# A change to a kernel

A Trainium2 kernel in Tile. Each change is traced through the code before it is run; then its result is given, and at the end why.

## The inputs

From the reference program:

~~~python
D_MODEL = 1024
BATCH = 1
SEQ = 256
DEPTH = 1
ATTN_HEADS = 6
ATTN_HEAD_DIM = 64
ATTN_WIDTH = ATTN_HEADS * ATTN_HEAD_DIM
MOBA_BLOCK = 256
MOBA_TOPK = 3
MOBA_QUERY_CHUNK = 64
SSD_HEADS = 6
SSD_HEAD_DIM = 64
SSD_WIDTH = SSD_HEADS * SSD_HEAD_DIM
SSD_GROUPS = 2
SSD_STATE = 128
SSD_CONV = 4
SSD_CHUNK = 128
XBC_WIDTH = SSD_WIDTH + 2 * SSD_GROUPS * SSD_STATE
POOL_WINDOWS = (2, 4, 8, 16)
POOL_GROUPS = len(POOL_WINDOWS)
POOL_GROUP_DIM = 64
POOL_WIDTH = POOL_GROUPS * POOL_GROUP_DIM
MIX_WIDTH = ATTN_WIDTH + SSD_WIDTH + POOL_WIDTH
IN_PROJ_WIDTH = 3 * ATTN_WIDTH + SSD_WIDTH + XBC_WIDTH + SSD_HEADS + POOL_WIDTH
FFN_HIDDEN = ((8 * D_MODEL // 3 + 255) // 256) * 256
NORM_EPS = 1e-6
NEG_INF = -1e30
CTX_LEN = 256
GRID_W = 64
N_HEADS = 8
HEAD_DIM = 64
D_ATTN = N_HEADS * 2 * HEAD_DIM
D_HYENA = D_MODEL
SHORT_CONV = 3
FILTER_EMB = 33
FILTER_ORDER = 64
DECAY_TARGET = 1e-2
FAST_DECAY_PCT = 0.3
SLOW_DECAY_PCT = 1.5
D_FF = 2816
ROPE_THETA = 10000.0
def setup_inputs(seed=0):
    out = dict(first_inputs(seed))
    for name, value in second_inputs(seed + 1).items():
        if name != "x":
            out[name + "_2"] = value
    return out
def setup_inputs(seed=0):
    import zlib
    import numpy as np
    out = dict(_drawn_inputs(seed))
    spreads = {}
    factors = {'conv_b': 3.688,
     'b_ada_2': 3.528,
     'norm_g_2': 4.758,
     'hy_conv_b_2': 8.0,
     'filt_b1_2': 6.502,
     'filt_b2_2': 5.885,
     'filt_b3_2': 4.794,
     'filt_freq_2': 8.0,
     'lambda_k1_2': 8.0,
     'subln_g_2': 8.0}
    for name, (base, spread) in spreads.items():
        noise = np.random.default_rng([zlib.crc32(name.encode()), seed]).standard_normal(out[name].shape)
        drawn = base * np.exp(spread * noise) if base else spread * noise
        out[name] = jnp.asarray(drawn.astype(out[name].dtype))
    for name, factor in factors.items():
        out[name] = (out[name] * factor).astype(out[name].dtype)
    return out
~~~

## The kernel

This version passes the check below. Parts that the changes do not touch are left out, as marked.

~~~python
import math
from contextlib import ExitStack
import numpy as np
import concourse.bass as bass
import concourse.tile as tile
import concourse.bacc as bacc
from concourse import mybir
from concourse.bass_utils import run_bass_kernel_spmd
F32 = mybir.dt.float32
F32R = mybir.dt.float32r
I32 = mybir.dt.int32
AF = mybir.ActivationFunctionType
OP = mybir.AluOpType
AX = mybir.AxisListType
T = 256
DM = 1024
HID1 = 2816
HID2 = 2816
# ... lines 19 to 25 left out
def groups_of(npairs, per):
    out = []
    i = 0
    while i < npairs:
        n = min(per, npairs - i)
        out.append((i, n))
# ... lines 32 to 40 left out
PARAMS = Cols()
for _name, _n in (("norm_ffn", 8), ("norm_g", 48), ("b_ada", 72),
# ... lines 43 to 49 left out
def rows(v):
    v = np.asarray(v).reshape(1, -1)
    return np.broadcast_to(v, (128, v.shape[1]))
def pad128(v):
    out = np.zeros((128, 1), np.float32)
    out[:v.shape[0], 0] = v
    return out
def kblocks(w):
    k, n = w.shape
    return w.reshape(k // 128, 128, n).transpose(1, 0, 2)
def chunked(w, width=CHUNK):
    k, n = w.shape
    return np.ascontiguousarray(
        w.reshape(k // 128, 128, n // width, width).transpose(2, 1, 0, 3))
def wide(w):
    k, n = w.shape
    return np.ascontiguousarray(
        w.reshape(2, k // 256, 128, n // 512, 512).transpose(3, 0, 2, 1, 4))
def down_groups(w, groups):
    return np.concatenate([wide(w[p0 * 256:(p0 + n) * 256]).reshape(-1) for p0, n in groups])
CAT_ORDER = (4, 5, 6, 7, 3, 0, 1, 2)
GRP1 = groups_of(HID1 // 256, 4)
GRP2 = groups_of(HID2 // 256, 4)
def const_tables():
# ... lines 74 to 83 left out
    for g, w in enumerate((2, 4, 8, 16)):
# ... lines 85 to 122 left out
    lo = math.log(1e-2) / 1.5
    hi = math.log(1e-2) / 0.3
    sd = np.arange(DM - 1, dtype=f32) / f32(DM - 1)
    deltas = np.concatenate([f32(lo) * (f32(1) - sd) + f32(hi) * sd, [f32(hi)]]).astype(f32)
    arg = (-tl[:, None] * np.abs(deltas)[None, :]).astype(f32)
    dec = np.exp(arg.astype(np.float64)).astype(f32)
    t["decay"] = dec[even_odd].reshape(2, 128, DM).transpose(1, 0, 2)
    return {k: np.ascontiguousarray(v.astype(np.float32)) for k, v in t.items()}
def prep(i):
    a = {}
    g = {k: np.asarray(v) for k, v in i.items()}
    a["x"] = g["x"].reshape(2, 128, DM)
    a["ctx"] = g["ctx_2"].reshape(2, 128, DM)
    a["gmix"] = np.ascontiguousarray(cols(g["norm_mix"]))
    a["gfin"] = g["norm_final"].reshape(1, DM)
    p = {
        "norm_ffn": cols(g["norm_ffn"]),
# ... lines 140 to 161 left out
    a["w_out"] = wide(g["w_out"][0].reshape(8, 128, DM)[list(CAT_ORDER)].reshape(DM, DM))
    a["w_gu"] = chunked(g["w_gate_up"][0])
    a["w_dn"] = down_groups(g["w_down"][0], GRP1)
    a["w_ada"] = np.ascontiguousarray(g["w_ada_2"][0].T.reshape(72, 128, DM))
    for s in range(2):
        a[f"w_fi{s}"] = chunked(g["w_ff_in_2"][0, s])
        a[f"w_fo{s}"] = down_groups(g["w_ff_out_2"][0, s], GRP2)
# ... lines 169 to 175 left out
    a["fw4"] = np.ascontiguousarray(np.concatenate([g["filt_w4_2"][0][:, :DM], g["filt_w4_2"][0][:, DM:]], axis=0))
    a.update(const_tables())
    return a
def body(ctx, tc, A, out, dbg=None):
    nc = tc.nc
    V, S, P, PE = nc.vector, nc.scalar, nc.gpsimd, nc.tensor
    dbg = dbg or {}
    cst = ctx.enter_context(tc.tile_pool(name="cst", bufs=1))
    wp = ctx.enter_context(tc.tile_pool(name="wp", bufs=1))
# ... lines 185 to 188 left out
    def view(t, shape):
        n = 1
        for d_ in shape[1:]:
            n *= d_
        v = t[0:shape[0], 0:n]
        if len(shape) == 3:
            v = v.rearrange("p (a b) -> p a b", a=shape[1])
        elif len(shape) == 4:
            v = v.rearrange("p (a b c) -> p a b c", a=shape[1], b=shape[2])
        elif len(shape) == 5:
            v = v.rearrange("p (a b c d) -> p a b c d", a=shape[1], b=shape[2], c=shape[3])
        return v
    def new(pool, cap, shape, dt, name, tag, bufs):
        return view(pool.tile([128, cap], dt, name=name, tag=tag, bufs=bufs), shape)
    def s8(name, shape, dt=F32):
        return new(big, 2048, shape, dt, name, "s8", NB8)
    def t2(name, shape, dt=F32):
# ... lines 206 to 213 stand in the diff
        return new(tmp, 16, shape, F32, name, "tiny", 16)
    def mm_ps(name, shape):
        return new(psp, 512, shape, F32, name, "mm", 4)
    def sm_ps(name, shape):
        return new(psp, 512, shape, F32, name, "sm", 4)
    def show(name, ap):
        if name in dbg:
            nc.sync.dma_start(dbg[name], ap)
    def f(ap):
        return ap.bitcast(F32)
    x = s8("x", [128, 2, DM])
    ident = cst.tile([128, 128], F32, name="ident")
    prm = cst.tile([128, PARAMS.n], F32, name="prm")
    gmix = cst.tile([128, 8], F32, name="gmix")
    for tb in range(2):
# ... lines 229 to 233 left out
    def pc(name, j=0, n=1):
        o, _ = PARAMS.at[name]
        return prm[:, o + j:o + j + n]
    ones = cst.tile([128, 128], F32, name="ones")
    V.memset(ones, 1.0)
    def split(src, hi, lo, eng=None):
        S.copy(hi, src)
        (eng or V).tensor_tensor(lo, src, f(hi), op=OP.subtract)
    def chunk(src, kb, w, eng=None, parts=2, apart=False):
        raw = new(wp, 2048, [128, kb, w], F32, "raw", "raw", 3)
        h0 = (kb + 1) // 2
        halves_ = ((0, h0), (h0, kb))
        if parts == 2:
            nc.sync.dma_start(raw, src)
        else:
            for a, b in halves_:
                nc.sync.dma_start(raw[:, a:b], src[:, a:b])
        his, los = [], []
        for (a, b), eng in zip(halves_, eng if isinstance(eng, tuple) else (eng, eng)):
            if not apart:
                hi = new(wp, 1024, [128, b - a, w], F32R, "whi", "whi", 4)
                lo = new(wp, 1024, [128, b - a, w], F32R, "wlo", "wlo", 4)
            elif a == 0:
                whole = [s8("wbig", [128, kb, w], F32R) for _ in range(2)]
            if apart:
                hi, lo = (t[:, a:b] for t in whole)
            n = 2 * (b - a) // parts
            for c in range(0, b - a, n):
                split(raw[:, a + c:a + c + n], hi[:, c:c + n], lo[:, c:c + n], eng)
            his.append(hi)
            los.append(lo)
        def get(k, c0, c1):
            i, kk = (0, k) if k < h0 else (1, k - h0)
            return his[i][:, kk, c0:c1], los[i][:, kk, c0:c1]
        return get
    def flat(name, off, kb, w=CHUNK):
        src = A[name]
# ... lines 271 to 274 left out
        PE.matmul(ps, wh, xh, start=first, stop=False)
        PE.matmul(ps, wh, xl, start=False, stop=False)
        return PE.matmul(ps, wl, xh, start=False, stop=last)
    def fm_block(ps, get, c0, hh, hl, ks):
        for n, k in enumerate(ks):
            mm = mm3(ps, get(k, c0, c0 + 128), (hh(k), hl(k)), n == 0, n == len(ks) - 1)
        return mm
    def fm_pair(items, hh, hl, ks):
        for n, k in enumerate(ks):
            for ps, get, c0 in items:
                mm3(ps, get(k, c0, c0 + 128), (hh(k), hl(k)), n == 0, n == len(ks) - 1)
    def tm_block(ps, get, w, hh, hl, tb, ks):
        t0 = tb * 128
        for n, k in enumerate(ks):
            wh, wl = get(k, 0, w)
            xh, xl = hh(k)[:, t0:t0 + 128], hl(k)[:, t0:t0 + 128]
            PE.matmul(ps, xh, wh, start=n == 0, stop=False)
            PE.matmul(ps, xh, wl, start=False, stop=False)
            PE.matmul(ps, xl, wh, start=False, stop=n == len(ks) - 1)
    def wide_part(ps, get, hh, hl, tb, k0, n, first, last):
        t0 = tb * 128
        for i in range(n):
            wh, wl = get(i, 0, 512)
            xh, xl = hh(k0 + i)[:, t0:t0 + 128], hl(k0 + i)[:, t0:t0 + 128]
# ... lines 299 to 301 left out
    def kb_of(t):
        return lambda k: t[:, k, :]
    def rsqrt(y, m, n):
# ... lines 305 to 308 left out
        for _ in range(3):
# ... lines 310 to 312 left out
    def sumsq(dst, src, eng=None):
        n = src.shape[-1]
        jk = new(tmp, 512, [128, n], F32, "jq", "t2", 6) if n <= 512 else wada("jq", [128, n])
        if eng is V:
# ... lines 317 to 319 left out
    def rstd(parts, scale=None):
        k = parts.shape[1]
        m = tiny("m", [128, k])
        mh = tiny("mh", [128, k])
        y = tiny("y", [128, k])
        h = tiny("h", [128, k])
        col = [slice(j, j + 1) for j in range(k)]
        if scale is None:
            for j, c in enumerate(col):
                V.tensor_scalar(m[:, c], parts[:, j, 0:1], parts[:, j, 1:2], EPS * DM, op0=OP.add, op1=OP.add)
        else:
            for j, c in enumerate(col):
                V.tensor_scalar(m[:, c], parts[:, j, 0:1], parts[:, j, 1:2], scale[:, c], op0=OP.add, op1=OP.mult)
            for j, c in enumerate(col):
                V.tensor_scalar(m[:, c], m[:, c], scale[:, c], EPS * DM, op0=OP.mult, op1=OP.add)
        V.tensor_scalar(y.bitcast(I32), m.bitcast(I32), -0.5, 1597463007.0 + 5 * 2 ** 23, op0=OP.mult, op1=OP.add)
        V.tensor_scalar(mh, m, -0.5 / DM, None, op0=OP.mult)
        for _ in range(3):
            for c in col:
                V.scalar_tensor_tensor(h[:, c], y[:, c], y[:, c], mh[:, c], op0=OP.mult, op1=OP.mult)
            for c in col:
                V.scalar_tensor_tensor(y[:, c], h[:, c], 1.5, y[:, c], op0=OP.add, op1=OP.mult)
        return y
    def by_token(src, r, share=()):
        xn = s8("xn", [128, 2, DM])
        for tb in range(2):
            for c in range(2):
                cs = slice(c * 512, c * 512 + 512)
                if tb == 1 and c in share:
                    V.tensor_scalar(xn[:, tb, cs], src[:, tb, cs], r[tb], None, op0=OP.mult)
                else:
# ... lines 351 to 358 stand in the diff
                V.tensor_scalar(xn[:, cs], src[:, cs], r, None, op0=OP.mult)
            else:
                S.activation(xn[:, cs], src[:, cs], AF.Copy, scale=r)
        return xn
    def halves(r):
        return [r[:, tb:tb + 1] for tb in range(2)]
    def turn(src, p, ps=None, tbs=(0, 1)):
        if ps is None:
            ps = sm_ps("tr", [128, 2, T])
        for i in range(2):
            b = 2 * p + i
            for tb in tbs:
                PE.transpose(ps[:, i, tb * 128:tb * 128 + 128], src[:, tb, b * 128:b * 128 + 128], ident)
        return ps
    def scaled(ps, p, gcol, shift, hi, lo):
        if shift is None:
            for i in range(2):
                S.activation(hi(2 * p + i), ps[:, i], AF.Copy, scale=gcol(2 * p + i))
                V.scalar_tensor_tensor(lo(2 * p + i), ps[:, i], gcol(2 * p + i), f(hi(2 * p + i)),
                                       op0=OP.mult, op1=OP.subtract)
            return
        t = t2("nt", [128, 2, T])
        for i in range(2):
            b = 2 * p + i
            S.activation(t[:, i], ps[:, i], AF.Identity, bias=shift(b), scale=gcol(b))
            V.tensor_copy(hi(b), t[:, i])
            V.tensor_tensor(lo(b), t[:, i], f(hi(b)), op=OP.subtract)
# ... lines 386 to 412 stand in the diff
        nc.sync.dma_start(dst, bass.AP(tensor=grows.tensor, offset=grows.offset + i * DM, ap=[[0, 128], [1, DM]]))
    def bcast_tok(r):
        ps = sm_ps("rb", [128, T])
        for j in range(2):
            b = t1("rbc", [128, 128])
            V.tensor_copy(b, r[:, j:j + 1].to_broadcast([128, 128]))
            PE.matmul(ps[:, j * 128:j * 128 + 128], b, ident, start=True, stop=True)
        return ps
    def pair_new(nm):
        return s8(nm + "h", [128, 8, T], F32R), s8(nm + "l", [128, 8, T], F32R)
    def wada(name, shape):
        return new(tmp, DM, shape, F32, name, "wada", 3)
    hh, hl = pair_new("hx")
    K8 = list(range(8))
    HH, HL = kb_of(hh), kb_of(hl)
    get0 = chunk(A["w_in"][0], 8, 256, parts=4)
# ... lines 429 to 431 left out
    for tb in range(2):
        for c in range(2):
            sumsq(sq0[:, tb, c:c + 1], x[:, tb, c * 512:c * 512 + 512], V if tb else None)
    r0 = rstd(sq0)
# ... lines 436 to 438 left out
    cc = s8("cc", [128, 2, DM])
    mod = cst.tile([128, 72], F32, name="mod")
    modc = cst.tile([128, 40], F32, name="modc")
    def ada(j0, j1):
        for c in range(j0, j1):
            w = wada("wada", [128, DM])
            nc.sync.dma_start(w, A["w_ada"][c])
            if c < 40:
                jk = wada("jk", [128, DM])
                V.scalar_tensor_tensor(jk, w, 1.0, cc[:, 1], op0=OP.mult, op1=OP.mult, accum_out=modc[:, c:c + 1])
            V.scalar_tensor_tensor(w, w, 1.0, cc[:, 0], op0=OP.mult, op1=OP.mult, accum_out=mod[:, c:c + 1])
    kscr = nc.dram_tensor("kscr", [128, 4, DM], F32, kind="Internal").ap()
    fs = cst.tile([128, 8], F32, name="fsum")
    def hyena_filter():
# ... lines 453 to 464 left out
        for l in range(3):
# ... lines 466 to 470 left out
            V.tensor_scalar(y, ps, pc(("fb1", "fb2", "fb3")[l])[0:M_], pc("ffreq")[0:M_], op0=OP.add, op1=OP.mult)
            n = t1("fn", [M_, T])
            V.tensor_scalar(n, y, 1.0 / (2 * math.pi), MAGIC, op0=OP.mult, op1=OP.add)
            V.tensor_scalar(n, n, MAGIC, None, op0=OP.subtract)
# ... lines 475 to 481 left out
        fwt = s8("fwt", [128, 2048])
        fw4 = fwt[:, 0:DM]
        tf = fwt[:, DM:DM + 512].rearrange("p (a b) -> p a b", a=4)
# ... lines 485 to 487 left out
        for hf in range(2):
            cs = slice(hf * 512, hf * 512 + 512)
            fsd = s8("fsd", [128, 2, 2, 512])
            fab = []
            for tb in range(2):
                dec = t2("dec", [128, 512])
# ... lines 494 to 498 left out
                a = t2("fa", [128, 512])
# ... lines 500 to 504 left out
                V.tensor_tensor(fsd[:, 1, tb], a, dec, op=OP.subtract)
# ... lines 506 to 508 left out
                fab.append(a)
# ... lines 510 to 518 left out
            fsds.append(fsd)
            yield
        for hf, fsd in enumerate(fsds):
            cs = slice(hf * 512, hf * 512 + 512)
            for i in range(2):
                parts = []
                for par in (i, 1 - i):
                    ps = sm_ps("ks", [128, 512])
                    PE.matmul(ps, tf[:, 2 * par + i], fsd[:, i, par], start=True, stop=True)
                    kt = t2("kt", [128, 512])
                    S.copy(kt, ps)
                    parts.append(kt)
                ks = t2("kt", [128, 512])
                P.tensor_tensor(ks, parts[0], parts[1], op=OP.add)
                P.tensor_tensor(parts[0], parts[0], parts[1], op=OP.subtract)
                for m, k_ in enumerate((ks, parts[0])):
                    nc.sync.dma_start(kscr[:, 2 * i + m, cs], k_)
                yield
    filt = hyena_filter()
    next(filt)
    xc = s8("xc", [128, 7, T])
    qk1 = s8("qk1", [128, 6, T])
    vz1 = s8("vz1", [128, 6 * T])
    v1 = vz1[:, 0:768].rearrange("p (b c) -> p b c", b=2)
    z1 = vz1[:, 768:1536].rearrange("p (b c) -> p b c", b=3)
    plm = s8("plm", [128, 3, 2, 16 + T])
# ... lines 545 to 547 left out
    def evac_win(ps, items):
        for j, (nm, i) in enumerate(items):
            src = ps[j]
            if nm == "xbc":
# ... lines 552 to 555 left out
                S.activation(t, src, AF.Identity, bias=pc("conv_b", i), scale=pc("conv_w", 3 * 7 + i))
                for k in range(3):
                    d = 3 - k
                    V.scalar_tensor_tensor(t[:, d:], src[:, :T - d], pc("conv_w", k * 7 + i), t[:, d:],
                                           op0=OP.mult, op1=OP.add)
                S.activation(xc[:, i], t, AF.Silu)
            elif nm == "q":
                V.scalar_tensor_tensor(qk1[:, i], src, 0.125, rb0, op0=OP.mult, op1=OP.mult)
            elif nm == "k":
                V.tensor_tensor(qk1[:, 3 + i], src, rb0, op=OP.mult)
            elif nm == "p":
# ... lines 567 to 571 left out
    def win_chunk(c):
        get = chunk(A["w_in"][c], 8, 256, (None, P if c in (1,2,3,4,5,6,7,8,) else None)) if c else get0
        if c == 0:
            ps = [mm_ps("win", [128, T]) for _ in range(2)]
            fm_pair([(ps[ob], get, ob * 128) for ob in range(2)], HH, HL, K8)
        else:
            ps = mm_ps("win", [128, 2, T])
            ps = [ps[:, ob] for ob in range(2)]
            for ob in range(2):
                mm = fm_block(ps[ob], get, ob * 128, HH, HL, K8)
            win_mm[c] = mm.ins
        evac_win(ps, WIN_BLOCKS[2 * c:2 * c + 2])
    def v_chunk(nm, w):
        getv = chunk(A[nm], 8, w, (None, P))
        ps = mm_ps("p" + nm, [128, 2, w])
        for tb in range(2):
            tm_block(ps[:, tb], getv, w, HH, HL, tb, K8)
# ... lines 589 to 597 left out
    next(filt)
    win_chunk(2)
    ps = v_chunk("w_v1", 134)
    nc.sync.dma_start(tri, A["tri"])
    nc.sync.dma_start(smask, A["smask"])
    for tb in range(2):
        S.activation(v1[:, tb, 256:384], ps[:, tb, 0:128], AF.Copy, scale=r0[:, tb:tb + 1])
        V.scalar_tensor_tensor(dtr[:, tb], ps[:, tb, 128:134], r0[:, tb:tb + 1], pc("dt_bias", 0, 6),
# ... lines 606 to 614 left out
    V.tensor_scalar(den, ab, 2.0, None, op0=OP.add)
    V.reciprocal(den, den)
    V.tensor_tensor(ab, ab, den, op=OP.mult)
    s2_ = tiny("s2", [128, 2, 6])
    V.tensor_tensor(s2_, ab, ab, op=OP.mult)
# ... lines 620 to 623 left out
    V.scalar_tensor_tensor(pol, pol, 2.0, ab, op0=OP.add, op1=OP.mult)
    dt = tiny("dt", [128, 2, 6])
    V.scalar_tensor_tensor(dt, dtr, 0.0, pol, op0=OP.max, op1=OP.add)
    dta = tiny("dta", [128, 2, 6])
    V.scalar_tensor_tensor(dta, dt, -1.0, bc6(al), op0=OP.mult, op1=OP.mult)
    ps = sm_ps("acu", [128, 2, 6])
# ... lines 630 to 634 left out
    ps = sm_ps("tot", [128, 6])
    PE.matmul(ps, ones, dta[:, 0], start=True, stop=True)
    dend = tiny("dend", [128, 6])
    V.tensor_tensor(dend, ps, acum[:, 0], op=OP.subtract)
    S.activation(dend, dend, AF.Exp)
    ssb = s8("ssb", [128, 2048])
# ... lines 641 to 645 left out
        ps = sm_ps("xT", [128, 6, 64])
# ... lines 647 to 650 left out
    ps = sm_ps("bT", [128, 2, 128])
# ... lines 652 to 655 left out
    ps = sm_ps("stt", [128, 6, 64])
# ... lines 657 to 660 left out
    ps = sm_ps("G", [128, 4, 128])
# ... lines 662 to 666 left out
    def ssd_decay(h):
# ... lines 668 to 673 left out
        M = t2("M", [128, 3, 128])
        S.activation(M[:, 2], psa[:, 1], AF.Exp)
        for c in range(2):
            V.scalar_tensor_tensor(M[:, c], psa[:, c], acum[:, c, h:h + 1], smask, op0=OP.subtract, op1=OP.add)
# ... lines 678 to 682 left out
    for b in range(3):
        psy = sm_ps("psy", [128, T])
        for hh_ in range(2):
# ... lines 686 to 689 left out
            M = Ms.pop(h)
# ... lines 691 to 693 left out
        V.scalar_tensor_tensor(xc[:, b], xc[:, b], pc("d_skip", b), psy, op0=OP.mult, op1=OP.add)
    next(filt)
    win_chunk(5)
    next(filt)
    csrc = A["cc"]
    nc.sync.dma_start(cc, bass.AP(tensor=csrc.tensor, offset=csrc.offset, ap=[[0, 128], [DM, 2], [1, DM]]))
# ... lines 700 to 714 left out
    ps = sm_ps("gst", [128, 2, 2])
    for tb in range(2):
# ... lines 717 to 723 left out
    for tb in range(2):
        RB = t2("RB", [128, 2, 192])
        V.tensor_copy(RB, r[:, tb, :, None].to_broadcast([128, 2, 192]))
        rbs.append(RB.rearrange("p a b -> p (a b)"))
    for b in range(3):
        ps = sm_ps("rbg", [128, T])
        for tb in range(2):
            PE.matmul(ps[:, tb * 128:tb * 128 + 128], rbs[tb][:, b * 128:b * 128 + 128], ident, start=True, stop=True)
        t = t1("nt", [128, T])
        V.scalar_tensor_tensor(t, ys[:, b], pc("ssd_norm", b), ps, op0=OP.mult, op1=OP.mult)
        split(t, ch[:, 3 + b], cl[:, 3 + b])
    pinv = t2("pinv", [128, 2, T])
# ... lines 736 to 742 left out
    P.tensor_tensor(A0[:, :, D], pl[:, :, D], pl[:, :, sh(1)], op=OP.add)
    P.tensor_tensor(A1[64:128, 0, D], A0[64:128, 0, D], A0[64:128, 0, sh(2)], op=OP.add)
    P.tensor_tensor(A1[:, 1, D], A0[:, 1, D], A0[:, 1, sh(2)], op=OP.add)
    P.tensor_copy(A1[0:64, 0, D], A0[0:64, 0, D])
    P.tensor_tensor(A0[:, 1, D], A1[:, 1, D], A1[:, 1, sh(4)], op=OP.add)
    P.tensor_tensor(A1[64:128, 1, D], A0[64:128, 1, D], A0[64:128, 1, sh(8)], op=OP.add)
    P.tensor_copy(A1[0:64, 1, D], A0[0:64, 1, D])
    P.tensor_tensor(A1[:, :, D], A1[:, :, D], pinv, op=OP.mult)
    P.tensor_tensor(A1[:, :, D], A1[:, :, D], pl[:, :, D], op=OP.subtract)
    for b in range(2):
        ps = sm_ps("pp", [128, T])
        PE.matmul(ps, pw[:, b], A1[:, b, D], start=True, stop=True)
        S.activation(ch[:, 6 + b], ps, AF.Copy, scale=pc("pool_scale", b))
        V.scalar_tensor_tensor(cl[:, 6 + b], ps, pc("pool_scale", b), f(ch[:, 6 + b]), op0=OP.mult, op1=OP.subtract)
    for c in (6, 7, 8):
        win_chunk(c)
    ps = v_chunk("w_v0", 256)
    for tb in range(2):
        S.activation(v1[:, tb, 0:256], ps[:, tb], AF.Copy, scale=r0[:, tb:tb + 1])
    def att_soft(h):
# ... lines 763 to 767 left out
        sm = t2("sm", [128, 3, 128])
        nm = tiny("nm", [128, 2])
        ssum = tiny("ssum", [128, 2])
        for i, (c0, c1) in enumerate(((1, 3), (0, 1))):
# ... lines 772 to 776 left out
        for i, (c0, c1) in enumerate(((1, 3), (0, 1))):
# ... lines 778 to 784 left out
    for b in range(3):
        po = sm_ps("po", [128, T])
        for hh_ in range(2):
# ... lines 788 to 791 left out
            next(filt, None)
            sm = Ps.pop(h)
# ... lines 794 to 796 left out
            PT = t2("PT", [128, 3, 128])
            S.copy(PT, pt)
            PE.matmul(po[o:o + 64, :], v1[:, 0, h * 64:h * 64 + 64], PT[:, 0:2].rearrange("p a c -> p (a c)"),
                      start=True, stop=False)
            PE.matmul(po[o:o + 64, 128:256], v1[:, 1, h * 64:h * 64 + 64], PT[:, 2], start=False, stop=True)
        split(po, ch[:, b], cl[:, b])
    show("cat_h", f(ch))
    show("cat_l", f(cl))
    CH, CL = (lambda i: ch[:, CAT_ORDER[i]]), (lambda i: cl[:, CAT_ORDER[i]])
    sq1 = tiny("sq1", [128, 2, 2])
    hh, hl = pair_new("hf")
    HFH, HFL = kb_of(hh), kb_of(hl)
    wps = {(c, tb): mm_ps("wo", [128, 512]) for c in range(2) for tb in range(2)}
    for c in range(2):
        get = chunk(A["w_out"][c, 0], 4, 512, P)
# ... lines 812 to 826 stand in the diff
            d = x[:, tb, c * 512:c * 512 + 512]
            V.tensor_tensor(d, d, wps[c, tb], op=OP.add)
            sumsq(sq1[:, tb, c:c + 1], d)
# ... lines 830 to 862 stand in the diff
        ga = chunk(A[wname][p], 8, 256)
        ua = chunk(A[wname][npairs + p], 8, 256)
        pg = [mm_ps("pg", [128, 512]) for _ in range(2)]
        pu = [mm_ps("pu", [128, 512]) for _ in range(2)]
        if p == 0:
            for s_ in (1, 0):
                cs = slice(s_ * T, s_ * T + T)
                SH, SL = (lambda k: jh(k)[:, cs]), (lambda k: jl(k)[:, cs])
                for ob in range(2):
                    fm_pair([(pg[ob][:, cs], ga, ob * 128), (pu[ob][:, cs], ua, ob * 128)], SH, SL, K8)
        else:
            for ps, get in ((pg, ga), (pu, ua)):
                for ob in range(2):
                    fm_block(ps[ob], get, ob * 128, jh, jl, K8)
        for ob in range(2):
            a = new(tmp, 512, [128, 512], F32, "sg", "sg", 2)
            S.activation(a, pg[ob], AF.Silu)
            ins = V.tensor_tensor(a, a, pu[ob], op=OP.mult)
            split(a, hid[q][:, 0, ob], hid[q][:, 1, ob])
        return ins
    def piece(wdn, off, n, c, half, eng=None):
        return chunk(flat(wdn, off + (2 * c + half) * n * 128 * 512, n, 512), n, 512, eng)
    def down(wdn, off, kb, streams, first, last, tail=False, eng=None, ahead={}):
        n = kb // 2
        def load(c, half, eng=None):
            return ahead.get((c, half)) or piece(wdn, off, n, c, half, eng)
        if tail:
            (h_, l_), sink = streams[0]
            ps = {(c, tb): mm_ps("pd", [128, 512]) for c in range(2) for tb in range(2)}
            for c in range(2):
                get = load(c, 0)
                for tb in range(2):
                    wide_part(ps[c, tb], get, h_, l_, tb, 0, n, True, False)
            gets = [load(c, 1) for c in range(2)]
            for tb in range(2):
                for c in range(2):
                    wide_part(ps[c, tb], gets[c], h_, l_, tb, n, n, False, True)
                    sink(ps[c, tb], c, tb, first, last)
            return
        for c in range(2):
            ps = {(i, tb): mm_ps("pd", [128, 512]) for i in range(len(streams)) for tb in range(2)}
            for half in range(2):
                get = load(c, half, eng if c == 1 else None)
                for i, ((h_, l_), sink) in enumerate(streams):
                    for tb in range(2):
# ... lines 908 to 922 stand in the diff
                hook()
            down(wdn, off, 2 * n, [(acc, sink)], gi == 0, last, tail and last)
            off += 2 * n * 128 * DM
    ADA1 = (1, 1, 2, 1, 2, 1, 2, 1, 2, 1, 2)
    ADA2 = (5, 6, 6, 6, 6, 6, 6, 6, 6, 3, 0)
    acc_ = [0]
    def ada_next(n):
        j0, j1 = acc_[0], acc_[0] + n
        if n == 0:
            return
        ada(j0, j1)
        acc_[0] = j1
        V.tensor_tensor(mod[:, j0:j1], mod[:, j0:j1], pc("b_ada", j0, n), op=OP.add)
        if j0 < 40:
            j1 = min(j1, 40)
            V.tensor_tensor(modc[:, j0:j1], modc[:, j0:j1], pc("b_ada", j0, j1 - j0), op=OP.add)
    def a_col(nm, m_, sc_, g_):
        t = cst.tile([128, 8], F32, name=nm)
        V.scalar_tensor_tensor(t, m_[:, 8 * sc_:8 * sc_ + 8], 1.0, pc("norm_g", 8 * g_, 8), op0=OP.add, op1=OP.mult)
# ... lines 942 to 944 left out
    def g_col(nm, m_, k, g_, half):
        t = cst.tile([128, 8], F32, name=nm)
        V.scalar_tensor_tensor(t, m_[:, 8 * k:8 * k + 8], 0.5 if half else 1.0, pc("norm_g", 8 * g_, 8),
                               op0=OP.mult, op1=OP.mult)
        return t
    cx = s8("ctx", [128, 2, DM])
    for tb in range(2):
# ... lines 952 to 955 left out
    def ctx_norm():
        joint.extend(s8("j", [128, 4, 512], F32R) for _ in range(4))
        sq = tiny("sqc", [128, 2, 2])
        for tb in range(2):
            for c in range(2):
                sumsq(sq[:, tb, c:c + 1], cx[:, tb, c * 512:c * 512 + 512])
        to_features(by_token(cx, halves(rstd(sq))), a_col("Ac0", modc, 1, 0), sh_col(modc, 0), jpart(0, 1), jpart(1, 1))
    sq2, sq2g = tiny("sq2", [128, 2, 2]), tiny("sq2g", [128, 2, 2])
    fin = {}
    def sink1(ps, c, tb, first, last):
        cs = slice(c * 512, c * 512 + 512)
        d = x[:, tb, cs]
        V.tensor_tensor(d, d, ps, op=OP.add)
        if last:
            if not fin:
                fin["g"] = s8("gfin", [128, 2048])[:, 0:DM]
                src = A["gfin"]
                nc.sync.dma_start(fin["g"], bass.AP(tensor=src.tensor, offset=src.offset, ap=[[0, 128], [1, DM]]))
                fin["x"] = s8("xg", [128, 2, DM])
            g = fin["x"][:, tb, cs]
# ... lines 976 to 982 stand in the diff
    r1 = rstd(sq2)
    r12 = rstd(sq2g, r1)
    V.tensor_tensor(r12, r12, r1, op=OP.mult)
    to_features(by_token(xg, halves(r12), (0, 1)), a_col("Ax0", mod, 1, 0), sh_col(mod, 0), jpart(0, 0), jpart(1, 0))
    for tb in range(2):
        S.activation(x[:, tb], xg[:, tb], AF.Copy, scale=r1[:, tb:tb + 1])
    show("xs", x)
    def post_norm(acc, r, res, tb, to=None, sqn=None, eng=None):
        for c in range(2):
            cs = slice(c * 512, c * 512 + 512)
            d = res[:, tb, cs]
            V.scalar_tensor_tensor(d, acc[:, tb, cs], r, d, op0=OP.mult, op1=OP.add)
            if to is not None:
                nc.sync.dma_start(to[tb, :, cs], d)
            if sqn is not None:
# ... lines 998 to 1011 stand in the diff
        r = halves(rstd(sq))
        for tb in range(2):
            post_norm(acc, r[tb], res, tb, None, sqn)
        to_features(by_token(res, halves(rstd(sqn)), (0, 1)), acol, scol, kb_of(h_[0]), kb_of(h_[1]))
    def into_mixer(nm, acc, sq, res, m_):
        h_ = pair_new("hm" + nm)
        next_input(acc, sq, res, a_col("A2" + nm, m_, 4, 2), sh_col(m_, 3), h_)
        return h_
    def ff_stream(nm, row):
        acc = s8("fo" + nm, [128, 2, DM])
        sq = tiny("sqf", [128, 2, 2])
        def sink(ps, c, tb, first, last):
# ... lines 1024 to 1032 left out
        return acc, sq, sink
# ... lines 1034 to 1036 left out
    for gi, (p0, n) in enumerate(GRP2):
        last = gi == len(GRP2) - 1
        hid = [s8("hid", [128, 2, 2, 512], F32R) for _ in range(n)]
        for q in range(n):
            p = p0 + q
            ins = up_joint(lambda k: joint[k // 4][:, k % 4], lambda k: joint[2 + k // 4][:, k % 4],
                           "w_fi0", HID2 // 256, p, hid, q)
            with tc.issue_after(ins.ins):
                ada_next(ADA2[p])
                if p == 8:
                    grow.append(s8("grow", [128, 2, DM]))
                    row_of(grow[0][:, 0], g_col("cgx", mod, 2, 1, True), 0)
                    row_of(grow[0][:, 1], g_col("cgc", modc, 2, 1, True), 1)
        hids = [tuple((lambda k, i=i, s_=s_: hid[k // 2][:, i, k % 2, s_ * T:s_ * T + T]) for i in range(2))
                for s_ in range(2)]
        kb = 2 * n
        if not last:
            down("w_fo0", off, kb, [(hids[0], sx[2]), (hids[1], sc_[2])], gi == 0, False)
            off += kb * 128 * DM
            continue
# ... lines 1057 to 1059 left out
        down("w_fo0", off, kb, [(hids[1], sc_[2])], False, True, eng=P, ahead=ahead)
# ... lines 1061 to 1063 left out
    (hh, hl), (hch, hcl) = hx, hc
    HH, HL, CHH, CHL = kb_of(hh), kb_of(hl), kb_of(hch), kb_of(hcl)
# ... lines 1066 to 1075 left out
    V.tensor_scalar(nlam, nlam, LAM_INIT, None, op0=OP.subtract)
    sg = cst.tile([128, 128], F32, name="sg8")
    V.tensor_scalar(sg, pc("subln", 0, 128), 1.0 - LAM_INIT, None, op0=OP.mult)
    def rotate(dst, ps, scale, eng):
        w = wada("rot", [128, 2, 2, T])
        src, sw = w[:, 0], w[:, 1]
        if scale is None:
            S.copy(src, ps)
        else:
            S.mul(src, ps, scale)
        V.stream_shuffle(sw, src, [(i + 16) % 32 for i in range(32)])
        eng.tensor_tensor(sw, sw, rope[:, None, 1, :].to_broadcast([128, 2, T]), op=OP.mult)
        eng.tensor_tensor(src, src, rope[:, None, 0, :].to_broadcast([128, 2, T]), op=OP.mult)
        eng.tensor_tensor(dst, src, sw, op=OP.add)
    qf = s8("qf", [128, 8, T])
    for c in range(4):
        get = chunk(A["w_in2"][12 + c], 8, 256)
        ps = mm_ps("pq", [128, 2, T])
        for ob in range(2):
            fm_block(ps[:, ob], get, ob * 128, HH, HL, K8)
        rotate(qf[:, 2 * c:2 * c + 2], ps, 0.125, P)
    LOW, HIGH = slice(0, 64), slice(64, 128)
    def proj_kv(c):
        kk = s8("kk", [128, 2, 2, 2 * T], F32R)
        get = chunk(A["w_in2"][16 + c], 8, 256)
        def stack(src, c0):
            d0, d1 = kk[:, 0, :, c0:c0 + T], kk[:, 1, :, c0:c0 + T]
            S.copy(d0[LOW], src[LOW])
            V.tensor_tensor(d0[HIGH], src[LOW], f(d0[LOW]), op=OP.subtract)
            S.copy(d1[HIGH], src[HIGH])
            V.tensor_tensor(d1[LOW], src[HIGH], f(d1[HIGH]), op=OP.subtract)
        ps = mm_ps("pk", [128, 2, T])
        for ob in range(2):
            fm_block(ps[:, ob], get, ob * 128, HH, HL, K8)
        r_ = t2("kr", [128, 2, T])
        rotate(r_, ps, None, V)
        stack(r_, 0)
        ps = mm_ps("pkc", [128, 2, T])
        for ob in range(2):
            fm_block(ps[:, ob], get, ob * 128, CHH, CHL, K8)
        stack(ps, T)
        qq = s8("qq", [128, 2048], F32R)[:, 0:1536].rearrange("p (a b c) -> p a b c", a=3, b=2)
        src = qf[:, 2 * c:2 * c + 2]
# ... lines 1119 to 1122 left out
        V.tensor_tensor(qq[LOW, 2], src[LOW], f(qq[LOW, 0]), op=OP.subtract)
        V.tensor_tensor(qq[HIGH, 2], src[HIGH], f(qq[HIGH, 1]), op=OP.subtract)
        vv = wada("vc", [128, 2, 2, 256])
        get = chunk(A["w_in2"][20 + c], 8, 256)
        for i, (a, b) in enumerate(((HH, HL), (CHH, CHL))):
            ps = mm_ps("pv", [128, 2, 256])
            for tb in range(2):
                tm_block(ps[:, tb], get, 256, a, b, tb, K8)
# ... lines 1131 to 1133 left out
    def diff_soft(kk, qq, hh_, qb):
# ... lines 1135 to 1138 left out
        for mp in range(2):
# ... lines 1140 to 1144 left out
            e = t2("e", [128, 512])
            S.activation(e, sc, AF.Exp, bias=nm[:, mp:mp + 1], accum_out=sm2[:, mp:mp + 1])
            pts.append(e)
# ... lines 1148 to 1153 left out
    def flush(n):
        while len(waiting) > n:
            waiting.pop(0)()
    def heads(c, kk, qq, vv):
        ss = tiny("ss", [128, 4])
        o = t2("o", [128, 2, 2, 128])
        todo = [(h, qb) for h in range(2) for qb in range(2)]
        soft = {todo[0]: diff_soft(kk, qq, *todo[0])}
# ... lines 1162 to 1168 left out
        def finish():
            V.tensor_scalar(ss, ss, 1.0 / 128, EPS, op0=OP.mult, op1=OP.add)
            rr = tiny("rr", [128, 4])
            rsqrt(rr, ss, 4)
            ps = sm_ps("oT", [128, 2, T])
            for h, qb in todo:
                V.scalar_tensor_tensor(o[:, h, qb], o[:, h, qb], rr[:, 2 * h + qb:2 * h + qb + 1], sg,
                                       op0=OP.mult, op1=OP.mult)
                PE.transpose(ps[:, h, qb * 128:qb * 128 + 128], o[:, h, qb], ident)
            split(ps, oh[:, 2 * c:2 * c + 2], ol[:, 2 * c:2 * c + 2])
        for n, (h, qb) in enumerate(todo):
            if n + 1 < len(todo):
                soft[todo[n + 1]] = diff_soft(kk, qq, *todo[n + 1])
            p = soft.pop((h, qb))
# ... lines 1183 to 1188 left out
            waiting.append(lambda h=h, qb=qb, PT=PT: values(h, qb, PT))
        flush(LAG2)
        waiting.append(finish)
# ... lines 1192 to 1196 left out
    u = s8("u", [128, 8, T])
    x0 = s8("x0", [128, 8, T])
    def conv3(dst, src, blk):
        S.activation(dst, src, AF.Identity, bias=pc("hy_b", blk), scale=pc("hy_w", 24 + blk))
        V.scalar_tensor_tensor(dst[:, 1:], src[:, :T - 1], pc("hy_w", blk), dst[:, 1:], op0=OP.mult, op1=OP.add)
        V.scalar_tensor_tensor(dst[:, :T - 1], src[:, 1:], pc("hy_w", 48 + blk), dst[:, :T - 1],
                               op0=OP.mult, op1=OP.add)
    def hy_chunk(c):
        get = chunk(A["w_in2"][c], 8, 256)
        ps = mm_ps("pz", [128, 2, T])
        for ob in range(2):
            fm_block(ps[:, ob], get, ob * 128, HH, HL, K8)
        return ps
    for c in range(4):
        ps = hy_chunk(4 + c)
        for ob in range(2):
            conv3(u[:, 2 * c + ob], ps[:, ob], 8 + 2 * c + ob)
        ps = hy_chunk(8 + c)
        v_ = t2("hv", [128, 2, T])
        for ob in range(2):
            conv3(v_[:, ob], ps[:, ob], 16 + 2 * c + ob)
        V.tensor_tensor(u[:, 2 * c:2 * c + 2], u[:, 2 * c:2 * c + 2], v_, op=OP.mult)
    tb8 = wada("tb8", [128, DM])
# ... lines 1220 to 1225 left out
    def conv_time(qc):
        ps = sm_ps("uTp", [128, 2, 2, 128])
# ... lines 1228 to 1230 left out
        uTs[qc] = t2("uT", [128, 2, 256])
        S.copy(uTs[qc].rearrange("p a (b c) -> p a b c", b=2), ps)
        for blk in (2 * qc, 2 * qc + 1):
            P.tensor_scalar(u[:, blk], u[:, blk], pc("hy_bias", blk), None, op0=OP.mult)
    def conv_freq(qc):
        uT = uTs.pop(qc)
# ... lines 1237 to 1243 left out
        ta = t2("ta", [128, 2, 256])
        S.copy(ta, pa)
        wsp = s8("wsp", [128, 2, 4, 256]).rearrange("p x (a b) c -> p x a b c", a=2)
        w, sp = wsp[:, 0], wsp[:, 1]
        for m, op in enumerate((OP.add, OP.subtract)):
            V.tensor_tensor(w[:, :, m], ta, pb, op=op)
        tb_ = t2("tb", [128, 2, 256])
        tc_ = t2("tc", [128, 2, 256])
        V.tensor_tensor(ta, w[:, 0], KA, op=OP.mult)
        P.tensor_tensor(tb_, w[:, 1], KB, op=OP.mult)
        V.tensor_tensor(ta, ta, tb_, op=OP.subtract)
        P.tensor_tensor(tc_, w[:, 0], KB, op=OP.mult)
        V.tensor_tensor(tb_, w[:, 1], KA, op=OP.mult)
        V.tensor_tensor(tb_, tb_, tc_, op=OP.add)
        for i, y in enumerate((ta, tb_)):
            for m, op in ((i, OP.add), (1 - i, OP.subtract)):
                V.tensor_tensor(sp[:, m, i], y[:, 0], y[:, 1], op=op)
        sps[qc] = sp
    def conv_back(qc):
        sp = sps.pop(qc)
        for c in range(2):
# ... lines 1265 to 1274 left out
            split(t, yh[:, blk], yl[:, blk])
    STAGES = {0: ((0, 0), ), 1: ((1, 0), ), 3: ((2, 0), (0, 1), ), 4: ((1, 1), ), 6: ((2, 1), (0, 2), ), 7: ((1, 2), ), 9: ((2, 2), (0, 3), ), 10: ((1, 3), ), 12: ((2, 3), )}
    done = [0]
    def between():
        for stage, qc in STAGES.get(done[0], ()):
            (conv_time, conv_freq, conv_back)[stage](qc)
        done[0] += 1
    for c in range(4):
        ps = hy_chunk(c)
        for ob in range(2):
            conv3(x0[:, 2 * c + ob], ps[:, ob], 2 * c + ob)
# ... lines 1286 to 1290 left out
    def gate(nm, base):
        th = s8(nm, [128, 8, T])
        for c in range(4):
            get = chunk(A["w_in2"][base + c], 8, 256)
            ps = mm_ps("pgt", [128, 2, T])
            for ob in range(2):
                fm_block(ps[:, ob], get, ob * 128, HH, HL, K8)
            S.activation(th[:, 2 * c:2 * c + 2], ps, AF.Tanh, scale=0.5)
# ... lines 1299 to 1301 left out
    for c in range(4):
        get = chunk(A["w_da"][c], 8, 256)
        ps = mm_ps("pda", [128, 2, T])
        for ob in range(2):
            fm_block(ps[:, ob], get, ob * 128, kb_of(oh), kb_of(ol), K8)
        d = thd[:, 2 * c:2 * c + 2]
        V.scalar_tensor_tensor(d, d, 1.0, ps, op0=OP.add, op1=OP.mult)
# ... lines 1309 to 1313 left out
    rows_ = s8("rows", [128, 2, DM])
# ... lines 1315 to 1317 left out
    for c in range(4):
        get = chunk(A["w_hy"][c], 8, 256)
        ps = mm_ps("phy", [128, 2, T])
        for ob in range(2):
            fm_block(ps[:, ob], get, ob * 128, kb_of(yh), kb_of(yl), K8)
        d = th[1][:, 2 * c:2 * c + 2]
        V.scalar_tensor_tensor(d, d, 1.0, ps, op0=OP.add, op1=OP.mult)
        V.tensor_tensor(d, d, th[0][:, 2 * c:2 * c + 2], op=OP.add)
        S.mul(mh_[:, 2 * c:2 * c + 2], d, 0.5)
        V.scalar_tensor_tensor(ml_[:, 2 * c:2 * c + 2], d, 0.5, f(mh_[:, 2 * c:2 * c + 2]),
                               op0=OP.mult, op1=OP.subtract)
    MH, ML = kb_of(mh_), kb_of(ml_)
    yo = s8("yo", [128, 2, DM])
    sqy = tiny("sqy", [128, 2, 2])
    gets = {(c, half): chunk(A["w_o"][c, half], 4, 512, None, 2, c == 1) for c in range(2) for half in range(2)}
    hh, hl = pair_new("h1")
    prep, stage = next_block(yo, sqy, x, a_col("Ax4", mod, 7, 4), sh_col(mod, 6), (hh, hl))
    for tb in range(2):
        for c in range(2):
            cs = slice(c * 512, c * 512 + 512)
            ps = mm_ps("pwo", [128, 512])
            for half in range(2):
                wide_part(ps, gets[c, half], MH, ML, tb, 4 * half, 4, half == 0, half == 1)
            sumsq(sqy[:, tb, c:c + 1], ps)
            V.tensor_tensor(yo[:, tb, cs], ps, mrow[:, cs], op=OP.mult)
        if tb == 0:
# ... lines 1344 to 1350 stand in the diff
def kernel(**inputs):
    arrays = prep(inputs)
    nc = bacc.Bacc("TRN2", target_bir_lowering=False, num_devices=1)
    A = {}
    feed = {}
    for k, v in arrays.items():
        nm = "in_" + k + "_dram"
        A[k] = nc.dram_tensor(nm, v.shape, F32, kind="ExternalInput").ap()
        feed[nm] = v
    out = nc.dram_tensor("out_0_dram", (2, 128, DM), F32, kind="ExternalOutput").ap()
    with tile.TileContext(nc) as tc, ExitStack() as ctx:
        body(ctx, tc, A, out)
    r = run_bass_kernel_spmd(nc, [feed], core_ids=[0])
    return np.asarray(r.results[0]["out_0_dram"]).reshape(1, T, DM)
~~~

## The check

Each version is built for the chip and then run in the instruction-level simulator with its race detector on. The run must end, and the outputs must be finite and agree with the reference within bounds. A version can fail by a data race, a semaphore race, a deadlock, NaN or inf, wrong values, a read of memory that it has not written, or a refusal by the build. The simulator fills memory that was never written with NaN and refuses most reads of bytes that still belong to an earlier tile. Tile gives a tile its slot at its first write; tiles of one tag take their slots in the order in which the code first writes them, while other ready work may be reordered; a deadlock over slots is found when the kernel is built.

## Change 1, to the kernel above

~~~diff
--- before.py
+++ after.py
@@ -206,8 +206,6 @@
         return new(tmp, 512, shape, dt, name, "t2", 6)
     def t1(name, shape, dt=F32):
         return new(tmp, 256, shape, dt, name, "t1", 6)
-    def t1024(name, shape):
-        return s8(name, [128, 2048])[:, 0:DM]
     def stat_acc(name):
         return new(tmp, 256, [128, T], F32, name, "stat", 1)
     def tiny(name, shape):
@@ -351,8 +349,7 @@
                     S.activation(xn[:, tb, cs], src[:, tb, cs], AF.Copy, scale=r[tb])
         return xn
     EV = ()
-    def token_block(src, r, share):
-        xn = t1024("xn", [128, DM])
+    def token_block(xn, src, r, share):
         for c in range(2):
             cs = slice(c * 512, c * 512 + 512)
             if c in share:
@@ -386,27 +383,30 @@
     def to_features(src, gcol, shift, hi, lo):
         for p in range(4):
             scaled(turn(src, p), p, gcol, shift, hi, lo)
-    def block_features(src, tb, gcol, shift, hi, lo):
+    def block_features(src, tb, gcol, shift, hi, lo, fill=None):
         ts = slice(tb * 128, tb * 128 + 128)
+        fill = fill or (lambda i: None)
+        fill(0)
         for q in range(2):
             ps = sm_ps("tr", [128, 4, 128])
             for i in range(4):
                 b = 4 * q + i
                 PE.transpose(ps[:, i], src[:, b * 128:b * 128 + 128], ident)
-            t = None if shift is None else t2("nt", [128, 4, 128])
+            t = t2("nt", [128, 4, 128])
             for i in range(4):
                 b = 4 * q + i
-                if shift is None:
-                    S.activation(hi(b)[:, ts], ps[:, i], AF.Copy, scale=gcol(b))
-                    V.scalar_tensor_tensor(lo(b)[:, ts], ps[:, i], gcol(b), f(hi(b)[:, ts]),
-                                           op0=OP.mult, op1=OP.subtract)
-                    continue
                 if i in EV:
-                    V.tensor_scalar(t[:, i], ps[:, i], gcol(b), shift(b), op0=OP.mult, op1=OP.add)
+                    if shift is None:
+                        V.tensor_scalar(t[:, i], ps[:, i], gcol(b), None, op0=OP.mult)
+                    else:
+                        V.tensor_scalar(t[:, i], ps[:, i], gcol(b), shift(b), op0=OP.mult, op1=OP.add)
+                elif shift is None:
+                    S.activation(t[:, i], ps[:, i], AF.Copy, scale=gcol(b))
                 else:
                     S.activation(t[:, i], ps[:, i], AF.Identity, bias=shift(b), scale=gcol(b))
                 V.tensor_copy(hi(b)[:, ts], t[:, i])
                 V.tensor_tensor(lo(b)[:, ts], t[:, i], f(hi(b)[:, ts]), op=OP.subtract)
+            fill(1 + q)
     grows = nc.dram_tensor("grows", [4, DM], F32, kind="Internal").ap()
     def row_of(dst, col, i):
         nc.sync.dma_start(bass.AP(tensor=grows.tensor, offset=grows.offset + i * DM, ap=[[1, 128], [128, 8]]), col)
@@ -812,15 +812,14 @@
         for tb in range(2):
             wide_part(wps[c, tb], get, CH, CL, tb, 0, 4, True, False)
     gets = [chunk(A["w_out"][c, 1], 4, 512, P) for c in range(2)]
-    xns = {}
+    xns = s8("xn", [128, 2, DM])
     def prep(tb):
-        xns[tb] = token_block(x[:, tb], rstd(sq1[:, tb:tb + 1]), (1,))
+        token_block(xns[:, tb], x[:, tb], rstd(sq1[:, tb:tb + 1]), (1,))
     def stage_ffn(tb):
         if tb:
             prep(tb)
-        for _ in range((3,1)[tb]):
-            next(filt, None)
-        block_features(xns[tb], tb, lambda b: pc("norm_ffn", b), None, HFH, HFL)
+        block_features(xns[:, tb], tb, lambda b: pc("norm_ffn", b), None, HFH, HFL,
+                       lambda i: [next(filt, None) for _ in range(((2,0,0), (2,0,0))[tb][i])])
     for tb in range(2):
         for c in range(2):
             wide_part(wps[c, tb], gets[c], CH, CL, tb, 4, 4, False, True)
@@ -830,33 +829,41 @@
         if tb == 0:
             prep(0)
     show("x1", x)
-    def up_single(h_, wname, npairs, p, hid, q, eng, stage):
-        SH, SL = h_
-        if p == 0:
-            stage(0)
-        ga = chunk(A[wname][p], 8, 256, eng if p == 0 else None)
-        ua = chunk(A[wname][npairs + p], 8, 256, eng if p == 0 else None)
-        pg = mm_ps("pg", [128, 2, T])
-        pu = mm_ps("pu", [128, 2, T])
-        if p == 0:
-            for tb in range(2):
-                if tb:
-                    stage(1)
-                for ps, get in ((pg, ga), (pu, ua)):
-                    tm_block(ps[:, tb], get, 256, SH, SL, tb, K8)
-        else:
-            for ps, get in ((pg, ga), (pu, ua)):
-                for ob in range(2):
-                    fm_block(ps[:, ob], get, ob * 128, SH, SL, K8)
+    def gated(pg, pu):
         a = new(tmp, 512, [128, 2, T], F32, "sg", "sg", 2)
         S.activation(a, pg, AF.Silu)
-        ins = V.tensor_tensor(a, a, pu, op=OP.mult)
-        if p == 0:
+        return a, V.tensor_tensor(a, a, pu, op=OP.mult)
+    def up_first(h_, wname, npairs, hid, stage, eng, big_):
+        todo = []
+        for q, (bg, bu) in enumerate(big_):
+            if q == 0:
+                stage(0)
+            todo.append((mm_ps("pg", [128, 2, T]), chunk(A[wname][q], 8, 256, eng, 2, bg)))
+            todo.append((mm_ps("pu", [128, 2, T]), chunk(A[wname][npairs + q], 8, 256, eng, 2, bu)))
+        for tb in range(2):
+            if tb:
+                stage(1)
+            for ps, get in todo:
+                tm_block(ps[:, tb], get, 256, *h_, tb, K8)
+        def finish(q):
+            a, _ = gated(todo[2 * q][0], todo[2 * q + 1][0])
             ps = sm_ps("hT", [128, 2, T])
             for tb in range(2):
                 for ob in range(2):
                     PE.transpose(ps[:, ob, tb * 128:tb * 128 + 128], a[:, tb, ob * 128:ob * 128 + 128], ident)
-            a = ps
+            split(ps, hid[q // 2][:, q % 2, 0], hid[q // 2][:, q % 2, 1])
+        return finish
+    def up_single(h_, wname, npairs, p, hid, q, before):
+        SH, SL = h_
+        ga = chunk(A[wname][p], 8, 256)
+        ua = chunk(A[wname][npairs + p], 8, 256)
+        pg = mm_ps("pg", [128, 2, T])
+        pu = mm_ps("pu", [128, 2, T])
+        for ps, get in ((pg, ga), (pu, ua)):
+            for ob in range(2):
+                fm_block(ps[:, ob], get, ob * 128, SH, SL, K8)
+            before()
+        a, ins = gated(pg, pu)
         split(a, hid[q // 2][:, q % 2, 0], hid[q // 2][:, q % 2, 1])
         return ins
     def up_joint(jh, jl, wname, npairs, p, hid, q):
@@ -908,15 +915,25 @@
                         wide_part(ps[i, tb], get, h_, l_, tb, half * n, n, half == 0, half == 1)
                         if half:
                             sink(ps[i, tb], c, tb, first, last)
-    def ffn_single(h_, wup, wdn, npairs, groups, sink, stage, each=None, hook=None, tail=False, eng=None):
+    def ffn_single(h_, wup, wdn, npairs, groups, sink, stage, big_, each=None, hook=None, tail=False, eng=None):
         off = 0
+        left = []
+        def before():
+            if left:
+                left.pop(0)()
         for gi, (p0, n) in enumerate(groups):
             hid = [s8("hid", [128, 2, 2, 2, T], F32R) for _ in range((n + 1) // 2)]
             for q in range(n):
-                ins = up_single(h_, wup, npairs, p0 + q, hid, q, eng, stage)
+                if p0 + q == 0:
+                    finish = up_first(h_, wup, npairs, hid, stage, eng, big_)
+                    left = [lambda q=q: finish(q) for q in range(len(big_))]
+                if p0 + q < len(big_):
+                    continue
+                ins = up_single(h_, wup, npairs, p0 + q, hid, q, before)
                 if each:
                     with tc.issue_after(ins.ins):
-                        each(p0 + q)
+                        for p in range(0 if p0 + q == len(big_) else p0 + q, p0 + q + 1):
+                            each(p)
             acc = (lambda k: hid[k // 4][:, (k // 2) % 2, 0, k % 2], lambda k: hid[k // 4][:, (k // 2) % 2, 1, k % 2])
             last = gi == len(groups) - 1
             if last and hook:
@@ -976,7 +993,7 @@
             V.tensor_tensor(g, d, fin["g"][:, cs], op=OP.mult)
             sumsq(sq2[:, tb, c:c + 1], d)
             sumsq(sq2g[:, tb, c:c + 1], g)
-    ffn_single((HFH, HFL), "w_gu", "w_dn", HID1 // 256, GRP1, sink1, stage_ffn,
+    ffn_single((HFH, HFL), "w_gu", "w_dn", HID1 // 256, GRP1, sink1, stage_ffn, ((False, False), ),
                each=lambda p: ada_next(ADA1[p]), hook=ctx_norm)
     show("x2", x)
     xg = fin["x"]
@@ -998,14 +1015,14 @@
                 sumsq(sqn[:, tb, c:c + 1], d, eng)
     def next_block(acc, sq, res, acol, scol, h_):
         sqn = tiny("sqn", [128, 2, 2])
-        xn = {}
+        xn = s8("xn", [128, 2, DM])
         def prep(tb):
             post_norm(acc, rstd(sq[:, tb:tb + 1]), res, tb, None, sqn, (V, None)[tb])
-            xn[tb] = token_block(res[:, tb], rstd(sqn[:, tb:tb + 1]), (0,))
+            token_block(xn[:, tb], res[:, tb], rstd(sqn[:, tb:tb + 1]), (0,))
         def stage(tb):
             if tb:
                 prep(tb)
-            block_features(xn[tb], tb, acol, scol, kb_of(h_[0]), kb_of(h_[1]))
+            block_features(xn[:, tb], tb, acol, scol, kb_of(h_[0]), kb_of(h_[1]))
         return prep, stage
     def next_input(acc, sq, res, acol, scol, h_):
         sqn = tiny("sqn", [128, 2, 2])
@@ -1344,7 +1361,7 @@
             prep(0)
     show("xs2", x)
     acc, sq, sink = ff_stream("x", lambda: frow)
-    ffn_single((kb_of(hh), kb_of(hl)), "w_fi1", "w_fo1", HID2 // 256, GRP2, sink, stage, tail=True, eng=P)
+    ffn_single((kb_of(hh), kb_of(hl)), "w_fi1", "w_fo1", HID2 // 256, GRP2, sink, stage, ((False, False), ), tail=True, eng=P)
     r = [rstd(sq[:, tb:tb + 1]) for tb in range(2)]
     for tb in range(2):
         post_norm(acc, r[tb], x, tb, out)
~~~

### Trace

1. Hunks in order.
   - `t1024` is deleted (an s8 helper).
   - `token_block` takes `xn` as an argument.
   - `block_features` gains `fill`; with no shift it now goes through a t2 tile `t` [128,4,128].
   - `xns` becomes one s8 tile [128,2,DM]; the filter steps change from (3,1) to (2,0,0) and (2,0,0).
   - `up_single` is split into `gated`, `up_first` and `up_single` with `before` (tags mm, sm, sg, whi/wlo, and s8 for hid).
   - `ffn_single` gains `big_`, `left` and a catch-up loop over `each`.
   - Both calls pass `((False, False), )`. `next_block` uses one s8 `xn`.

2. Names and arguments. The two `block_features` calls and the two `token_block` calls printed all have the new form, and no printed line still uses `t1024`; left-out lines cannot be checked. `chunk(A[wname][q], 8, 256, eng, 2, bg)` binds eng, parts=2, apart=False. `tm_block(ps[:, tb], get, 256, *h_, tb, K8)` fills ps, get, w, hh, hl, tb, ks in order. In `left = [lambda q=q: finish(q) for q in range(len(big_))]` the default takes the comprehension's q, and the outer loop's q is untouched. `before` reads `left` from the enclosing call, so it sees the reassignment. `stage_ffn` calls body's `prep`, which is rebound only after the first feed-forward has been traced. These all close.

3. The s8 tile `xn`. Previously each token block took one 2048-wide slot and used half of it. Now one slot holds both blocks: 2*1024 = 2048 columns, which equals the cap. Its first write is in `prep(0)`, where the first old tile was also first written. It lives until `stage(1)`. Does the longer life starve another s8 tile? Between `stage(0)` and `stage(1)` the printed s8 first writes are only the two halves of `pair_new`, written in `block_features` for tb 0, when the old `xn[0]` was also live. The old `xn[1]` needed a slot at `prep(1)`; that request is gone. Peak demand does not rise on this account.

4. Writes and reads of `xn`. `prep(0)` writes `xns[:, 0]` in two 512 halves, one on V and one on S. The transposes read `src[:, b*128:b*128+128]` for b 0..7, all 1024 columns. `prep(1)` writes `xns[:, 1]` before `block_features(..., 1, ...)` reads it. Every byte read was written, and Tile orders each read after its write. The two tb halves are disjoint.

5. Filter steps. Tb 0 now runs 2 and tb 1 runs 2: four in all, as 3+1 did. So `kscr` receives the same set of writes before later readers. Could a filter tile held longer block `hh`/`hl`? The tail of the generator yields four times, (hf,i) = (0,0), (0,1), (1,0), (1,1). If these four are what remains, the old tb 0 left (1,1) and the new one leaves (1,0) and (1,1). In both, fsd of hf 1 and `fwt` are live when `hh` is first written, while fsd of hf 0 has had its last read. The s8 load would then be identical. The exact number of steps already consumed lies partly in left-out lines, so a small doubt over slots remains; no printed line shows a shortage.

6. `block_features` without a shift. `S.activation(t[:, i], ps[:, i], AF.Copy, scale=gcol(b))` reads PSUM and writes fp32 SBUF; the deleted branch used the same function with the same [128,1] scale. Then `V.tensor_copy(hi, t)` rounds into float32r, and `lo = t - f(hi)` holds the rest. Hi+lo again represents ps*gcol. `EV` is empty, so the V branch never runs. For t2, each q takes one of 6 slots, and the filter's three `kt` tiles precede it with all their consumers already in the code. With tb=0, q=0, b runs 0..3, and with q=1, 4..7: all eight feature blocks are written at columns `ts`, and tb 1 fills the other 128. It closes.

7. `up_first`. One entry, so todo = [(pg, ga), (pu, ua)]. Two chunks take 4 whi and 4 wlo, exactly the bufs, and nothing more is asked until after the tb 1 matmuls. For tb 0: pg[:,0], then pu[:,0]; `stage(1)`; then pg[:,1], pu[:,1]. Each tile is 2*256 = 512 fp32, one bank. Does the start of pg[:,1] harm pg[:,0]? The Trainium skill's PSUM page says a first matmul clears bits over the bank, not data; the pg[:,0] group is finished by then and its columns are not rewritten, so its data stands.

8. The delayed finish. At q=0 the loop continues after building `left`. At q=1, `up_single` runs fm_block for pg(1), two obs, then `before()` runs `finish(0)`; it then runs pu(1) and an empty `before()`. Live mm tiles: pg0, pu0, pg1, and then pu1, four against 4 bufs. pg0 and pu0 are last read by `gated` inside `finish(0)`, which needs nothing from p=1. The earlier four `wo` tiles have all been added into x in preceding code, and in the second call the `pwo` tiles have likewise been read before. At p=2, pg reuses the pg0 slot, already read. No cycle appears.

9. Contents of `finish`. `a` is [128, 2, T], token-major: index tb, 256 features. The transposes read `a[:, tb, ob*128:...]` and write `ps[:, ob, tb*128:...]`, giving features by tokens; four writes cover all 512 columns. `split` then writes `hid[0][:, 0, 0]` and `[:, 0, 1]`, each [128,2,T]. This matches `acc`, which reads `hid[k // 4][:, (k // 2) % 2, 0, k % 2]` for k=0,1. For q=1, k=2,3 read the second pair. sg needs two tiles over 2 bufs, and the first one's reader precedes the second's writer.

10. Is hid complete before `down`? In group 0, n=4: q=0 via finish, q=1..3 via `up_single`. `before` at q=1 always empties `left` (one item). Middle group: p0=4, no skip, so four normal writes. Last group: n=3, `(n+1)//2` = 2 tiles, q 0..2, k 0..5; the unwritten fourth place is not read. The first write of hid moves behind pg(1) only, and no other printed s8 first write comes between.

11. `each`. At p=1, equal to len(big_), the loop is range(0, 2), so `ada_next(1)` runs twice, making up p=0; at p=2 it is range(2, 3), at p=10 range(10, 11). The column counts are unchanged. `issue_after(ins.ins)` uses the instruction returned by `gated`, the V multiply; the V instructions it defers come later in code and feed nothing before it. In the second call `each` is None.

12. Correction to step 5's doubt, as to weight: even if fewer than four steps remained, the change would keep at most the last fsd and `fwt` alive until `stage(1)`, whereas the old code asked for a fresh `xn` slot there. A shortage is not shown, only not excluded.

13. Weighing. No wrong index, unwritten read, illegal operand or PSUM overlap was found. The riskiest new access is `finish(0)`, reading pg0 and pu0 after p=1's matmuls have begun. It is closed by `new(psp, 512, shape, F32, name, "mm", 4)`, which holds all four tiles at once. The remaining possible fault is an s8 slot cycle around the moved filter steps, which printed lines do not support. The forecast is a pass.

Verdict before the run: it passes the check (chance of passing: 88 in 100).

### Result

The version passed the check.

## Why change 1 passed

A near version read memory that it had not written, or went out of bounds:

~~~text
RuntimeError: Attempt to read data for sbuf tensor modc_176 (id: 32) accessed memory that's partially uninitialized
~~~

From that version to this one:

~~~diff
--- before.py
+++ after.py
@@ -933,5 +933,6 @@
                 if each:
                     with tc.issue_after(ins.ins):
-                        each(p0 + q)
+                        for p in range(0 if p0 + q == len(big_) else p0 + q, p0 + q + 1):
+                            each(p)
             acc = (lambda k: hid[k // 4][:, (k // 2) % 2, 0, k % 2], lambda k: hid[k // 4][:, (k // 2) % 2, 1, k % 2])
             last = gi == len(groups) - 1
~~~

The easiest place to break was the adaptation schedule. `up_first` now handles pair 0, and `continue` skips the rest of that trip, so `each(0)` never runs there. `each` is `ada_next(ADA1[p])`, which advances `acc_[0]` and fills the next columns of `mod` and `modc`.

`ADA1` sums to 16, exactly the columns that `ctx_norm`, the hook before the last `down`, needs: `sh_col(modc, 0)`, whose body is left out, presumably for the first eight, and `a_col("Ac0", modc, 1, 0)`, which reads `m_[:, 8 * sc_:8 * sc_ + 8]`, columns 8 to 15.

The near version called only `each(p0 + q)`. Pair 0's one column was lost, the count reached 15, and column 15 of `modc` was unwritten at the hook. Its message, `modc_176` "partially uninitialized", fits; the `a_col` read is the likely one, since the message names no instruction.

Here `range(0 if p0 + q == len(big_) else p0 + q, p0 + q + 1)` gives 0 and 1 at pair 1, and single values afterwards, so all 16 columns are written. In the kernel before the change, `each(p0 + q)` ran for every q. The deciding rule, that every byte is written before it is read, is the stated check; the counts come from the code.

On a chip. No chip run of this version is shown, and a pass in the simulator leaves that open.

The trace in hindsight. The pass was reached with the right closing step: step 11 shows `ada_next(1)` running twice at pair 1, though step 13 ranked `finish(0)` as the riskiest access instead.

Step 6 is false in "the filter's three `kt` tiles precede it": `((2,0,0), (2,0,0))` runs two steps in `fill(0)`, and each tail step makes three, so six while tail steps remain.

Step 5 leaned on left-out filter lines; the pass settles its s8 slot doubt for this build. Step 12 bounded the case of fewer than four remaining steps but did not close it.

To carry over. When a loop trip is moved out and skipped with `continue`, list every per-trip callback it still owed and sum what those callbacks write against the first reader, here 16 columns before `ctx_norm`.
